# A change to a kernel

A Trainium2 kernel in Tile. Each change is traced through the code before it is run; then its result is given, and at the end why.

## The inputs

From the reference program:

~~~python
D_MODEL = 1024
BATCH = 1
SEQ = 256
DEPTH = 2
GRID_W = 64
D_MIX = D_MODEL
GROUP_W = D_MIX // 4
HEAD_DIM = 64
CONV_A_WIDTH = 31
GQA_HEADS = GROUP_W // HEAD_DIM
GQA_KV_HEADS = 2
CHUNK = 128
SGU_GROUPS = GROUP_W // HEAD_DIM
SGU_GROUP_DIM = GROUP_W // SGU_GROUPS
MLA_HEADS = GROUP_W // HEAD_DIM
MLA_Q_LORA = 3 * D_MODEL // 16
MLA_KV_LORA = D_MODEL // 8
MLA_NOPE = 64
MLA_ROPE = 32
MLA_V = GROUP_W // MLA_HEADS
Q_BLOCK = 128
ROPE_THETA = 10000.0
D_FF = 2816
FFN_CONV_WIDTH = 3
DEEPNORM_ALPHA = (2 * DEPTH) ** 0.25
DEEPNORM_BETA = (8 * DEPTH) ** -0.25
LN_EPS = 1e-5
RMS_EPS = 1e-6
SPLIT_SIZES = (2 * GROUP_W,
               GQA_HEADS * HEAD_DIM,
               GQA_KV_HEADS * HEAD_DIM,
               GQA_KV_HEADS * HEAD_DIM,
               2 * GROUP_W,
               MLA_Q_LORA,
               MLA_KV_LORA,
               MLA_ROPE)
D_IN_PROJ = sum(SPLIT_SIZES)
FFN_RESIDUAL = 0.5
SSD_HEADS = 16
SSD_HEAD_DIM = 64
SSD_GROUPS = 2
BLOCK = 128
def setup_inputs(seed=0):
    out = dict(first_inputs(seed))
    for name, value in second_inputs(seed + 1).items():
        if name != "x":
            out[name + "_2"] = value
    return out
def setup_inputs(seed=0):
    import zlib
    import numpy as np
    out = dict(_drawn_inputs(seed))
    spreads = {}
    factors = {'conv_a_b': 6.826,
     'ln_a_g': 8.0,
     'ln_a_b': 8.0,
     'qk_norm_q': 8.0,
     'qk_norm_k': 8.0,
     'sgu_ln_g': 8.0,
     'sgu_ln_b': 8.0,
     'sgu_b': 8.0,
     'mla_q_norm': 8.0,
     'mla_kv_norm': 8.0,
     'ffn_conv_b': 5.047,
     'mem_norm_2': 7.318,
     'mem_knorm_2': 8.0,
     'ssd_conv_b_2': 3.876,
     'attn_bqkv_2': 4.558,
     'attn_qnorm_2': 7.924,
     'attn_knorm_2': 8.0,
     'attn_sinks_2': 117.503,
     'attn_bo_2': 4.145,
     'xattn_norm_2': 8.0,
     'xattn_qnorm_2': 8.0}
    for name, (base, spread) in spreads.items():
        noise = np.random.default_rng([zlib.crc32(name.encode()), seed]).standard_normal(out[name].shape)
        drawn = base * np.exp(spread * noise) if base else spread * noise
        out[name] = __import__('jax').numpy.asarray(drawn.astype(out[name].dtype))
    for name, factor in factors.items():
        out[name] = (out[name] * factor).astype(out[name].dtype)
    return out
~~~

## The kernel

This version passes the check below. Parts that the changes do not touch are left out, as marked.

~~~python
import math
from contextlib import ExitStack
import numpy as np
import concourse.bass as bass
import concourse.tile as tile
from concourse import mybir
F32 = mybir.dt.float32
F32R = mybir.dt.float32r
AF = mybir.ActivationFunctionType
ALU = mybir.AluOpType
AX = mybir.AxisListType
PSUM = bass.MemoryType.PSUM
P = 128
T = 256
D = 1024
DFF = 2816
NBLK = DFF // P
ALPHA = 4 ** 0.25
LN_EPS = 1e-5
RMS_EPS = 1e-6
BIG = float(2.0 ** 100)
CUT = 512
MIX1 = "D0 A0 D1 A1 Q0 v16 Q1 U d1 S0 v18 b1 S1 d0 c b0 o3 a v28 o2"
# ... lines 24 to 30 stand in the diff
XOFF = (48, 48, 0, 48, 0, 0, 48, 48, 0, 0, 48, 48, 0)
WIN_A, WIN_D, WIN_Q, WIN_SV, WIN_U = 0, 4096, 6912, 11008, 13056
BR1 = dict(g6=(0, 384), gcq=(384, 576), gckv=(576, 704), svg=(704, 960), svb=(960, 1216))
BR1_N = 1216
BR_SSD = dict(dtb=(0, 16), alog=(16, 32), dsk=(32, 48))
BR_SWA = dict(gq=(0, 64), gk=(64, 128), sink=(128, 144))
CK = dict(ident=(0, 128), triu=(128, 256), neg=(256, 384), cb=(384, 512), sb=(512, 640),
          cd=(640, 704), sd=(704, 768), corr=(768, 832))
CK_N = 832
PP = {}
_o = 0
for _n, _w in (("caw", 2 * 2 * 31), ("cab", 4), ("lag", 4), ("lab", 4), ("fcw", 2 * 44 * 3),
               ("fcb", 2 * 44), ("scw", 12 * 4), ("scb", 12), ("psc", 8)):
    PP[_n] = (_o, _o + _w)
    _o += _w
PP_N = _o
SECT = None
class Kern:
    def __init__(self, tc, ctx, a, out):
        self.tc, self.nc, self.a, self.out = tc, tc.nc, a, out
        self.ctx = ctx
# ... lines 52 to 54 left out
        self.wraw = sb("wraw", 3)
        self.whi = sb("whi", 4)
        self.wlo = sb("wlo", 4)
        self.wk = sb("wk", 2)
# ... lines 59 to 63 left out
        for t in range(2):
            x = self.cp.tile([P, D], F32, name=f"x{t}")
            nc.sync.dma_start(out=x, in_=a["x"][t * P:(t + 1) * P, :])
            self.x.append(x)
# ... lines 68 to 79 left out
    def p1(self, n, i):
        s, e = PP[n]
        return self.pp[:, s + i:s + i + 1]
    def bank(self, tag, shape, bufs=None):
        return self.ps.tile(shape, F32, name=tag, tag=tag, bufs=bufs or {"acc": 4, "up": 2, "tr": 2}[tag])
    def load(self, src, n, cut=CUT):
        nc = self.nc
        k = src.shape[0]
        r = self.wraw.tile([P, 2048], F32, name="wr", tag="wr")[:k, :n]
        nc.sync.dma_start(out=r, in_=src)
        h = self.whi.tile([P, 2048 + 64], F32R, name="wh", tag="wh")[:k, HIGH:HIGH + n]
        l = self.wlo.tile([P, 2048], F32R, name="wl", tag="wl")[:k, :n]
        for c in range(0, n, cut):
            s = slice(c, min(n, c + cut))
# ... lines 94 to 96 left out
    def shifted(self, pool, k, name, bufs=1, by=HIGH):
        t = pool.tile([P, k * T + 64], F32R, name=name, tag=name, bufs=bufs)
        return t[:, by:by + k * T].rearrange("p (k t) -> p k t", k=k)
    def loadk(self, src, k, n, cut=CUT):
        h, l = self.load(src, k * n, cut)
        return h.rearrange("p (k n) -> p k n", k=k), l.rearrange("p (k n) -> p k n", k=k)
# ... lines 103 to 105 left out
    def defer(self, key, cols, fn):
        if cols:
            self.pending.append([key, cols, fn])
        else:
            fn()
    def settle(self, key):
        for p in [p for p in self.pending if p[0] == key]:
            self.pending.remove(p)
            with self.tc.issue_after(self.last):
                p[2]()
    def passed(self, cols):
# ... lines 117 to 119 left out
        for p in due:
            self.pending.remove(p)
            with self.tc.issue_after(self.last):
                self.fence = p[2](), 30
    def product(self, *args, **kw):
        if self.fence is None:
            m = self.nc.tensor.matmul(*args, **kw)
        else:
            ins, n = self.fence
            self.fence = (ins, n - 1) if n > 1 else None
            with self.tc.issue_after(ins):
                m = self.nc.tensor.matmul(*args, **kw)
        self.last = m.ins
        return m
    def mm3(self, out, sh, sl, mh, ml, first, last):
# ... lines 135 to 137 left out
        mm(out, sl, mh, start=False, stop=last)
        self.passed(3 * math.prod(mh.shape[1:]))
    def mmb(self, out, t, wp, c0, c1, part=range(8)):
        self.settle(("x", t))
        xh, xl = self.xT
        s = slice(t * P, (t + 1) * P)
        n = 8 // len(wp)
        for kk in part:
            (h, l), k = wp[kk // n], kk % n
            self.mm3(out, xh[:, kk, s], xl[:, kk, s], h[:, k, c0:c1], l[:, k, c0:c1], kk == 0, kk == 7)
# ... lines 148 to 172 left out
        g = (pool or self.wk).tile([P, D], F32, name="gb", tag="gb", bufs=2)
        self.nc.sync.dma_start(out=g, in_=src.to_broadcast([P, D]))
        return g
    def ln_stats(self, src, width):
        nc = self.nc
        nb = (width + 511) // 512
        st = self.wk.tile([P, 2, 6], F32, name="bst", tag="bst", bufs=3)
        mv = self.wk.tile([P, 2], F32, name="mv", tag="mv", bufs=3)
        for i in range(nb):
            nc.vector.bn_stats(out=st[:, i, :], in_=src[:, i * 512:min(width, (i + 1) * 512)])
        nc.vector.bn_aggr(out=mv, in_=st[:, :nb, :])
# ... lines 184 to 191 left out
    def transposes(self, src, n, dst_h, dst_l, w=P, rows=P):
        pt = self.bank("tr", [P, 4, P])
        for k in range(n):
            last = self.nc.tensor.transpose(pt[:w, k, :], src[:, k * w:(k + 1) * w], self.ident)
        self.split(pt[:w, :n, :], dst_h, dst_l)
        return last.ins
    def to_xT(self, src, n, t):
        s = slice(t * P, (t + 1) * P)
        return self.transposes(src, 4, self.xT[0][:, n * 4:n * 4 + 4, s], self.xT[1][:, n * 4:n * 4 + 4, s])
    def norm_ln(self, t, g, b, xT=True, late=(0, 0)):
        nc, x = self.nc, self.x[t]
        m, r = self.ln_stats(x, D)
        for n in range(2):
            s = slice(n * 512, (n + 1) * 512)
            nc.vector.scalar_tensor_tensor(out=x[:, s], in0=x[:, s], scalar=m, in1=g[:, s], op0=ALU.subtract, op1=ALU.mult)
            nc.vector.scalar_tensor_tensor(out=x[:, s], in0=x[:, s], scalar=r, in1=b[:, s], op0=ALU.mult, op1=ALU.add)
            if xT:
                self.defer(("x", t), late[t], lambda n=n, s=s: self.to_xT(x[:, s], n, t))
    def norm_rms(self, t, g, src=None, late=LATE_RMS):
        nc, x = self.nc, (self.x[t] if src is None else src)
        ss = self.wk.tile([P, 40], F32, name="ss", tag="ss", bufs=3)
        for n in range(2):
            j = self.wk.tile([P, 512], F32, name="jk", tag="jk", bufs=1)
            nc.scalar.activation(out=j, in_=x[:, n * 512:(n + 1) * 512], func=AF.Square, accum_out=ss[:, n:n + 1])
        nc.vector.tensor_tensor(out=ss[:, 2:3], in0=ss[:, 0:1], in1=ss[:, 1:2], op=ALU.add)
        r = self.rstd(ss[:, 2:3], 1, 1.0 / D, RMS_EPS)
        for n in range(2):
            s = slice(n * 512, (n + 1) * 512)
            xn = self.wk.tile([P, 512], F32, name="xn", tag="xn", bufs=2)
# ... lines 221 to 233 stand in the diff
                for n in range(2):
                    c = slice(n * 512, (n + 1) * 512)
                    for k in range(2):
                        self.mm3(acc[t][n], oh[:, kb + k, s], ol[:, kb + k, s], wh[:, k, c], wl[:, k, c],
                                 first and k == 0, last and k == 1)
        return piece, acc
    def project(self, oh, ol, wsrc, order, early, fin):
        piece, acc = self.projector(wsrc, len(order))
        for j in order[:early]:
            piece(j, oh, ol, 2 * j)
        for t in range(2):
            for j in order[early:]:
                piece(j, oh, ol, 2 * j, (t,))
            fin(t, acc[t])
    def residual(self, t, acc, mode):
        nc = self.nc
        for n in range(2):
            x = self.x[t][:, n * 512:(n + 1) * 512]
            if mode == "alpha":
                nc.vector.scalar_tensor_tensor(out=x, in0=x, scalar=ALPHA, in1=acc[n], op0=ALU.mult, op1=ALU.add)
            elif mode == "half":
                nc.vector.scalar_tensor_tensor(out=x, in0=acc[n], scalar=0.5, in1=x, op0=ALU.mult, op1=ALU.add)
            else:
                nc.vector.tensor_tensor(out=x, in0=acc[n], in1=x, op=ALU.add)
    def finisher(self, mode, post, last=False):
        def fin(t, acc):
            self.residual(t, acc, mode)
            if t == 0 and not last:
# ... lines 262 to 264 left out
    def ffn(self, wi, wo, conv, fin, nj=11, tail=3, nf=2, between=None):
        nc, tc = self.nc, self.tc
        with tc.tile_pool(name="ffn", bufs=2) as fp:
# ... lines 268 to 275 left out
            def evac(b, pu):
# ... lines 277 to 282 left out
                else:
                    y = fp.tile([P, 2, T], F32, name="y", tag="y", bufs=2)
                    for h in range(2):
                        ch = conv * 44 + h * 22 + b
                        w = lambda i: self.p1("fcw", ch * 3 + i)
                        nc.scalar.activation(out=y[:, h], in_=pu[:, h], func=AF.Identity, scale=w(1), bias=self.p1("fcb", ch))
# ... lines 289 to 296 left out
            def first():
                ws = [self.loadk(wi[:, b * 2048:(b + 1) * 2048], 8, 256) for b in range(nf)]
                us = {}
                pus = [self.bank("acc", [P, 2, T]) for b in range(nf)]
                for t in range(2):
                    for b in range(nf):
                        pt = self.bank("up", [P, 512])
                        self.mmb(pt[:, :256], t, [ws[b]], 0, 256)
# ... lines 305 to 316 left out
            def up(b):
                w = self.loadk(wi[:, b * 2048:(b + 1) * 2048], 8, 256, 1024 if b > 5 else CUT)
                pu = [self.bank(tag, [P, 2, T]) for tag in ("up", "tr")]
# ... lines 320 to 323 left out
            acc = [[self.bank("acc", [P, 512]) for n in range(2)] for t in range(2)]
            WD = {}
            def downw(j):
                WD[j] = self.loadk(wo[:, j * 2048:(j + 1) * 2048], 2, 1024, 1024)
            def down(j, t):
                gh, gl = G[j]
                wh, wl = WD[j]
                s = slice(t * P, (t + 1) * P)
                for n in range(2):
                    c = slice(n * 512, (n + 1) * 512)
                    for k in range(2):
                        self.mm3(acc[t][n], gh[:, k, s], gl[:, k, s], wh[:, k, c], wl[:, k, c], j == 0 and k == 0, j == nj - 1 and k == 1)
            for j in range(1, nj):
                for b in (2 * j, 2 * j + 1):
                    if b >= nf:
                        up(b)
# ... lines 340 to 345 left out
            for t in range(2):
                for j in range(nj - tail, nj):
                    down(j, t)
                fin(t, acc[t])
    def softmax(self, sp, sc, nh, w, scale, ri):
        nc = self.nc
        st = sp.tile([P, 4, 2], F32, name="sm", tag="sm", bufs=4)
        nc.vector.reduce_max(out=st[:, 0, :nh], in_=sc[:, :nh, :w], axis=AX.X)
        nc.vector.tensor_scalar(out=st[:, 1, :nh], in0=st[:, 0, :nh], scalar1=-scale, scalar2=None, op0=ALU.mult)
        pr = sp.tile([P, 2, T], F32, name="pr", tag="w2", bufs=6)
        for h in range(nh):
            nc.scalar.activation(out=pr[:, h, :w], in_=sc[:, h, :w], func=AF.Exp, scale=scale, bias=st[:, 1, h:h + 1], accum_out=st[:, 2, h:h + 1])
        nc.vector.reciprocal(out=ri, in_=st[:, 2, :nh])
        return pr
    def rope(self, sp, src, nh, q, C, S, out):
        nc = self.nc
        w = 4 * q
        m1 = sp.tile([P, 384], F32, name="m1", tag="w15", bufs=6)[:, :nh * w]
        m2 = sp.tile([P, 384], F32, name="m2", tag="w15", bufs=6)[:, :nh * w]
        bc = lambda t: t.unsqueeze(1).to_broadcast([P, nh, w])
        nc.vector.tensor_tensor(out=m1.rearrange("p (n w) -> p n w", n=nh), in0=src, in1=bc(C), op=ALU.mult)
        s5 = src.rearrange("p n (a b q) -> p n a b q", a=2, b=2)
        m5 = m2.rearrange("p (n a b q) -> p n a b q", n=nh, a=2, b=2)
        t5 = bc(S).rearrange("p n (a b q) -> p n a b q", a=2, b=2)
        for b in range(2):
            nc.vector.tensor_tensor(out=m5[:, :, :, b, :], in0=s5[:, :, :, 1 - b, :], in1=t5[:, :, :, b, :], op=ALU.mult)
        nc.vector.tensor_tensor(out=out, in0=m1.rearrange("p (n w) -> p n w", n=nh), in1=m2.rearrange("p (n w) -> p n w", n=nh), op=ALU.add)
    def mixer1(self, l, fin):
# ... lines 374 to 376 left out
        with tc.tile_pool(name="mx", bufs=1) as sp:
# ... lines 378 to 385 left out
            oh = self.shifted(sp, 8, "oh")
            ol = sp.tile([P, 8, T], F32R, name="ol", tag="ol")
# ... lines 388 to 390 left out
            wA = [self.loadk(win[:, WIN_A + i * 2048:WIN_A + (i + 1) * 2048], 4, 512) for i in range(2)]
            def gated(t):
                pa = self.bank("acc", [P, 512])
                self.mmb(pa, t, wA, 0, 512)
                sg = sp.tile([P, 256], F32, name="sig", tag="w1", bufs=6)
# ... lines 396 to 401 left out
            ca = sp.tile([P, 2, T], F32, name="ca", tag="w2", bufs=6)
            taps = [(b, k) for k in range(31) for b in range(2)]
            def conv(n):
                for b, k in taps[:n]:
                    w = self.p1("caw", (l * 2 + b) * 31 + k)
                    if k == 0:
                        nc.vector.tensor_scalar(out=ca[:, b], in0=aT[:, b, 0:T], scalar1=w, scalar2=self.p1("cab", l * 2 + b), op0=ALU.mult, op1=ALU.add)
# ... lines 409 to 411 left out
            def conv_norm():
                conv(len(taps))
                oa = sp.tile([P, 2, T], F32, name="oa", tag="w2", bufs=6)
                for t in range(2):
                    ts_ = slice(t * P, (t + 1) * P)
                    pt = self.bank("tr", [P, 4, P])
                    for b in range(2):
                        tr(pt[:, b, :], ca[:, b, ts_], self.ident)
                    pv = pt[:, :2, :].rearrange("p a b -> p (a b)")
                    m, r = self.ln_stats(pv, 256)
                    xa = sp.tile([P, 256], F32, name="xa", tag="w1", bufs=6)
# ... lines 423 to 426 left out
                    for b in range(2):
                        nc.scalar.activation(out=oa[:, b, ts_], in_=pt2[:, b, :], func=AF.Silu, scale=self.p1("lag", l * 2 + b), bias=self.p1("lab", l * 2 + b))
                    self.split(oa[:, :, ts_], oh[:, 0:2, ts_], ol[:, 0:2, ts_])
# ... lines 430 to 432 left out
            wl = {}
            def latent(t):
                if t == 0:
                    wl["D"] = [self.loadk(win[:, WIN_D + i * 1408:WIN_D + (i + 1) * 1408], 4, 352) for i in range(2)]
                pd = self.bank("acc", [P, 512])
                self.mmb(pd[:, :352], t, wl["D"], 0, 352)
# ... lines 439 to 458 left out
                if t == 0:
                    wl["uq"] = self.loadk(a["w_uq"][l], 2, 384)
                    wl["ukv"] = self.load(a["w_ukv"][l], 512)
                pq = self.bank("up", [P, 512])
                for k in range(2):
                    self.mm3(pq[:, :384], ch[:96, k, :], cl[:96, k, :], wl["uq"][0][:, k, :], wl["uq"][1][:, k, :], k == 0, k == 1)
                pk = self.bank("up", [P, 512])
                self.mm3(pk, ch[:, 2, :], cl[:, 2, :], *wl["ukv"], True, True)
                qf = sp.tile([P, 4, 96], F32, name="qf", tag="w15", bufs=6)
                kf = sp.tile([P, 4, 96], F32, name="kf", tag="w15", bufs=6)
                q3 = pq[:, :384].rearrange("p (n w) -> p n w", n=4)
                k3 = pk.rearrange("p (n w) -> p n w", n=4)
                nc.scalar.copy(qf[:, :, :64], q3[:, :, :64])
                self.rope(sp, q3[:, :, 64:], 4, 8, cd, sd, qf[:, :, 64:])
# ... lines 473 to 482 left out
            def grouped(t):
                if t == 0:
                    wl["Q"] = [self.loadk(win[:, WIN_Q + i * 2048:WIN_Q + (i + 1) * 2048], 4, 512) for i in range(2)]
                pq = self.bank("acc", [P, 512])
                self.mmb(pq, t, wl["Q"], 0, 512)
                jk = sp.tile([P, 384], F32, name="jk1", tag="w15", bufs=6)
                nc.scalar.activation(out=jk, in_=pq[:, :384], func=AF.Square)
# ... lines 490 to 493 left out
                nc.vector.tensor_tensor(out=xn, in0=pq[:, :384].rearrange("p (n w) -> p n w", n=6), in1=bro("g6").rearrange("p (n w) -> p n w", n=6), op=ALU.mult)
                nc.scalar.copy(vb[t], pq[:, 384:])
# ... lines 496 to 499 left out
                q2 = qk.rearrange("p n w -> p (n w)")
                for k in range(3):
                    tr(pt[:, k, :], q2[:, k * P:(k + 1) * P], self.ident)
                nc.scalar.copy(qkT[:, :, t * P:(t + 1) * P], pt[:, :3, :])
            def attend(scores, vget, scale, kb, qt):
                qs = slice(qt * P, (qt + 1) * P)
                po = self.bank("up", [P, 512])
                ri = sp.tile([P, 4], F32, name="ri", tag="ri", bufs=2)
                scs = [self.bank("acc", [P, 2, T]) for u in range(2)]
                for m in range(2):
                    for u in range(2):
                        lh, rh = scores(u, m, qs)
                        nc.tensor.matmul(scs[u][:, m, :], lh, rh, start=True, stop=True)
                for u in range(2):
                    pr = self.softmax(sp, scs[u], 2, T, scale, ri[:, 2 * u:2 * u + 2])
                    pt = self.bank("tr", [P, 4, P])
                    for m in range(2):
                        for kt in range(2):
                            tr(pt[:, m * 2 + kt, :], pr[:, m, kt * P:(kt + 1) * P], self.ident)
                    pT = sp.tile([P, 4, P], F32, name="pT", tag="w2", bufs=6)
                    nc.scalar.copy(pT, pt)
                    for m in range(2):
                        for kt in range(2):
                            nc.tensor.matmul(po[:, (2 * u + m) * 64:(2 * u + m + 1) * 64], pT[:, m * 2 + kt, :], vget(u, m, kt), start=kt == 0, stop=kt == 1)
                ot = sp.tile([P, 4, 64], F32, name="ot", tag="w1", bufs=6)
                nc.vector.tensor_tensor(out=ot, in0=po[:, :256].rearrange("p (n w) -> p n w", n=4), in1=ri.unsqueeze(2).to_broadcast([P, 4, 64]), op=ALU.mult)
                self.transposes(ot.rearrange("p n w -> p (n w)"), 2, oh[:, kb:kb + 2, qs], ol[:, kb:kb + 2, qs])
            def att_d(qt):
                attend(lambda u, m, qs: (qTd[:, 2 * u + m, qs], kTd[:, 2 * u + m, :]),
                       lambda u, m, kt: vd[kt][:, 2 * u + m, :], 96 ** -0.5, 6, qt)
            def att_b(qt):
                attend(lambda u, m, qs: (qkT[u * 64:(u + 1) * 64, m, qs], qkT[u * 64:(u + 1) * 64, 2, :]),
                       lambda u, m, kt: vb[kt][:, u * 64:(u + 1) * 64], 64 ** -0.5, 2, qt)
            svn = {}
            def gate(t):
                if t == 0:
                    wl["S"] = self.loadk(win[:, WIN_SV:WIN_SV + 2048], 8, 256)
                pv = self.bank("acc", [P, 512])
                self.mmb(pv[:, :256], t, [wl["S"]], 0, 256)
                sv = sp.tile([P, 256], F32, name=f"sv{t}", tag="w1", bufs=6)
# ... lines 540 to 544 left out
            uT = sp.tile([P, 2, T], F32, name="uT", tag="w2", bufs=6)
            def gated_u():
                wU = self.loadk(win[:, WIN_U:WIN_U + 2048], 8, 256)
                pu = self.bank("up", [P, 2, T])
# ... lines 549 to 551 left out
            def spatial():
                pc = self.bank("up", [P, 2, T])
                oc = sp.tile([P, 2, T], F32, name="oc", tag="w2", bufs=6)
                for t in range(2):
                    ts_ = slice(t * P, (t + 1) * P)
                    for g in range(4):
                        nc.tensor.matmul(pc[(g % 2) * 64:(g % 2) * 64 + 64, g // 2, ts_], svn[t][:, g * 64:(g + 1) * 64], sgw[:, g, :], start=True, stop=True)
                    nc.vector.tensor_tensor(out=oc[:, :, ts_], in0=pc[:, :, ts_], in1=sgb, op=ALU.add)
                nc.vector.tensor_tensor(out=oc, in0=oc, in1=uT, op=ALU.mult)
                self.split(oc, oh[:, 4:6, :], ol[:, 4:6, :])
            fn = dict(A=gated, v=conv, a=lambda _: conv_norm(), D=latent, Q=grouped, d=att_d, b=att_b, S=gate,
                      U=lambda _: gated_u(), c=lambda _: spatial())
            proj = []
            def out(j, tiles=(0, 1)):
                if not proj:
                    proj.extend(self.projector(wout, 4))
                proj[0](j, oh, ol, 2 * j, tiles)
            fn["o"] = out
            for step in MIX1.split():
                fn[step[0]](int(step[1:] or 0))
# ... lines 572 to 575 left out
    def memory(self):
# ... lines 577 to 579 left out
        with tc.tile_pool(name="mem", bufs=1) as sp:
# ... lines 581 to 584 left out
            for t in range(2):
                m = sp.tile([P, D], F32, name=f"m{t}")
                nc.sync.dma_start(out=m, in_=a["mem"][t * P:(t + 1) * P, :])
                self.norm_rms(t, g, src=m, late=(0, 0))
            for n in range(4):
                w = [self.loadk(a["mem_wkv"][:, n * 4096 + i * 2048:n * 4096 + (i + 1) * 2048], 4, 512) for i in range(2)]
                for t in range(2):
                    pm = self.bank("acc", [P, 512])
                    self.mmb(pm, t, w, 0, 512)
                    v = sp.tile([P, 512], F32, name="mv", tag="mv", bufs=3)
                    if n < 2:
# ... lines 596 to 604 left out
                        kt = sp.tile([P, 4, P], F32, name="kt", tag="kt", bufs=2)
                        nc.scalar.copy(kt, pt)
                        nc.scalar.dma_start(out=self.memk[:, n * 4:n * 4 + 4, t * P:(t + 1) * P], in_=kt)
# ... lines 608 to 610 left out
    def xattn(self, i_, fin):
        nc, tc, a = self.nc, self.tc, self.a
        with tc.tile_pool(name="xa", bufs=1) as sp:
# ... lines 614 to 617 left out
            oh = self.shifted(sp, 8, "oh")
            ol = sp.tile([P, 8, T], F32R, name="ol")
            wq = a["xattn_wq"][i_]
            w = {}
            def query_a(i):
                t, n = i % 2, i // 2
                if n not in w:
                    w[n] = [self.loadk(wq[:, n * 4096 + k * 2048:n * 4096 + (k + 1) * 2048], 4, 512) for k in range(2)]
                held["p", i] = self.bank("acc", [P, 512])
                self.mmb(held["p", i], t, w[n], 0, 512, range(4))
            def query(i):
                t, n = i % 2, i // 2
                pq = held.pop(("p", i))
                self.mmb(pq, t, w[n], 0, 512, range(4, 8))
                ss = sp.tile([P, 2], F32, name="xs", tag="xs", bufs=2)
                qn = sp.tile([P, 512], F32, name="qn", tag="qn", bufs=2)
                for h in range(2):
                    nc.scalar.activation(out=qn[:, h * T:(h + 1) * T], in_=pq[:, h * T:(h + 1) * T], func=AF.Square, scale=1.0 / 16, accum_out=ss[:, h:h + 1])
                r = self.rstd(ss, 2, 1.0, RMS_EPS)
                for h in range(2):
                    nc.vector.scalar_tensor_tensor(out=qn[:, h * T:(h + 1) * T], in0=pq[:, h * T:(h + 1) * T], scalar=r[:, h:h + 1], in1=gq, op0=ALU.mult, op1=ALU.mult)
                held["q", i] = qn
            def query_t(i):
                t, n = i % 2, i // 2
                ts_ = slice(t * P, (t + 1) * P)
                self.transposes(held.pop(("q", i)), 4, qh[:, n * 4:n * 4 + 4, ts_], ql[:, n * 4:n * 4 + 4, ts_])
            kv, held = [], {}
            def scores(i):
                t, n = i % 2, i // 2
                if not kv:
                    kv.append(self.loadk(self.memk.rearrange("p a b -> p (a b)"), 8, T))
                    kv.append(self.loadk(self.memv.rearrange("p a b -> p (a b)"), 2, D))
                mk = kv[0]
                ts_ = slice(t * P, (t + 1) * P)
                sc = self.bank("up", [P, 2, T])
                for h in range(2):
                    for k in range(2):
                        b = n * 4 + h * 2 + k
                        self.mm3(sc[:, h], qh[:, b, ts_], ql[:, b, ts_], mk[0][:, b, :], mk[1][:, b, :], k == 0, k == 1)
                rr = sp.tile([P, 2], F32, name="ri", tag="ri", bufs=4)
                held["s", i] = self.softmax(sp, sc, 2, T, 1.0 / 16, rr), rr
            def weights_t(i):
                pr, rr = held.pop(("s", i))
                ph = sp.tile([P, 4, P], F32R, name="ph", tag="ph", bufs=2)
                pl = sp.tile([P, 4, P], F32R, name="pl", tag="pl", bufs=2)
                self.transposes(pr.rearrange("p a b -> p (a b)"), 4, ph, pl)
                held["w", i] = ph, pl, rr
            def values(i):
                n = i // 2
                mv = kv[1]
                ph, pl, rr = held.pop(("w", i))
                po = self.bank("acc", [P, 2, T])
                for h in range(2):
                    c = slice((2 * n + h) * T, (2 * n + h + 1) * T)
                    for k in range(2):
                        self.mm3(po[:, h], ph[:, h * 2 + k, :], pl[:, h * 2 + k, :], mv[0][:, k, c], mv[1][:, k, c], k == 0, k == 1)
                ot = sp.tile([P, 2, T], F32, name="ot", tag="ot", bufs=2)
                nc.vector.tensor_tensor(out=ot, in0=po, in1=rr.unsqueeze(2).to_broadcast([P, 2, T]), op=ALU.mult)
                held["o", i] = ot
            def values_t(i):
                t, n = i % 2, i // 2
                ts_ = slice(t * P, (t + 1) * P)
                ot = held.pop(("o", i))
                self.transposes(ot.rearrange("p a b -> p (a b)"), 4, oh[:, n * 4:n * 4 + 4, ts_], ol[:, n * 4:n * 4 + 4, ts_])
            proj, cnt = [], [0, 0]
            def out(i):
                if not proj:
                    proj.extend(self.projector(a["xattn_wo"][i_], 4))
                proj[0](i // 2, oh, ol, i // 2 * 2, (i % 2,))
# ... lines 687 to 689 left out
            fn = dict(q=query_a, Q=query, t=query_t, s=scores, T=weights_t, b=values, c=values_t, o=out)
            for step in XA.split():
                fn[step[0]](int(step[1:]))
    def ssd(self, fin):
# ... lines 694 to 699 left out
        with tc.tile_pool(name="sd", bufs=1) as sp:
# ... lines 701 to 717 left out
            def gate_z(i):
                n, t = i // 2, i % 2
                if t == 0:
                    sz[n] = k4("sz")
                    zw[n] = [self.loadk(win[:, Z + n * 4096 + k * 2048:Z + n * 4096 + (k + 1) * 2048], 4, 512) for k in range(2)]
                pz = self.bank("acc", [P, 512])
                self.mmb(pz, t, zw[n], 0, 512)
                nc.scalar.activation(out=sz[n][:, t], in_=pz, func=AF.Silu)
            f = lambda n: sp.tile([P, 2, 16], F32, name=n)
            xd, e, q, s2, dt, adt, nac = f("xd"), f("e"), f("q"), f("s2"), f("dt"), f("adt"), f("nac")
# ... lines 728 to 731 left out
            def steps(_):
                pw = self.bank("up", [P, 2, T])
                self.mmw(pw[:16], self.loadk(win[:, DT:DT + 128], 8, 16), 0, 16)
# ... lines 735 to 748 left out
                V.tensor_tensor(out=s2, in0=e, in1=e, op=ALU.mult)
                V.tensor_scalar(out=q, in0=s2, scalar1=1.0 / 19, scalar2=None, op0=ALU.mult)
                for k in (17, 15, 13, 11, 9, 7, 5, 3):
                    V.scalar_tensor_tensor(out=q, in0=q, scalar=1.0 / k, in1=s2, op0=ALU.add, op1=ALU.mult)
# ... lines 753 to 756 left out
                pa = self.bank("up", [P, 2, P])
# ... lines 758 to 766 left out
            def conv(pu, ch, out):
                y = sp.tile([P, T], F32, name="cy", tag="cy", bufs=2)
                w = lambda k: self.p1("scw", ch * 4 + k)
                nc.scalar.activation(out=y, in_=pu, func=AF.Identity, scale=w(3), bias=self.p1("scb", ch))
# ... lines 771 to 773 left out
            def xbc(i, out):
                w = self.loadk(win[:, XBC + i * 2048:XBC + (i + 1) * 2048], 8, 256)
                pu = self.bank("up", [P, 2, T])
# ... lines 777 to 780 left out
            CT = sp.tile([P, 2, T], F32, name="CT")
# ... lines 782 to 784 left out
            def bmat(_):
# ... lines 786 to 791 left out
                for g in range(2):
                    for c in range(2):
                        s = slice(c * P, (c + 1) * P)
# ... lines 795 to 797 left out
            def xpart(i):
# ... lines 799 to 806 left out
                s = slice((i % 2) * 256, (i % 2 + 1) * 256)
                nc.scalar.copy(xs[i // 2][:, :, s], pt.rearrange("p t b n -> p t (b n)"))
            def decays(g):
                Es = []
                dte = sp.tile([P, 8], F32, name="dte", tag="dte", bufs=2)
                for q4 in range(2):
                    E = k4("E").rearrange("p a (b c) -> p (a b) c", b=2).rearrange("p j (c l) -> p j c l", c=2)
                    for jp in range(2):
                        pa = self.bank("tr", [P, 2, 2, P])
                        for jj in range(2):
                            j = g * 8 + q4 * 4 + jp * 2 + jj
# ... lines 818 to 822 left out
                        for jj in range(2):
                            j = g * 8 + q4 * 4 + jp * 2 + jj
                            for c in range(2):
                                nc.scalar.activation(out=E[:, jp * 2 + jj, c, :], in_=pa[:, jj, c, :], func=AF.Exp, bias=nac[:, c, j:j + 1])
                    nc.vector.tensor_copy(dte[:, q4 * 4:q4 * 4 + 4].unsqueeze(2), E[:, :, 0, P - 1:P])
                    for c in range(2):
                        nc.vector.tensor_tensor(out=E[:, :, c, :], in0=E[:, :, c, :], in1=cb[:, g, c, :].unsqueeze(1).to_broadcast([P, 4, P]), op=ALU.mult)
                    Es.append(E)
                dec[g] = Es, dte
            def core(g):
                Es, dte = dec.pop(g)
                gs = slice(g * 512, (g + 1) * 512)
# ... lines 835 to 842 left out
                st = f2("st").rearrange("p a b -> p (a b)")
                nc.scalar.copy(st, pst)
                pyo = self.bank("tr", [P, 512])
                nc.tensor.matmul(pyo, CT[:, g, P:], st, start=True, stop=True)
# ... lines 847 to 851 left out
                for t in range(2):
                    py = self.bank("up", [P, 512])
# ... lines 854 to 863 left out
                    s = slice(t * P, (t + 1) * P)
# ... lines 865 to 869 left out
            def pool(g):
                w = self.loadk(win[:, POOL + g * 2048:POOL + (g + 1) * 2048], 8, 256)
                pu = self.bank("up", [P, 2, T])
# ... lines 873 to 889 left out
            def pool_out(g):
                mh, ml = pooled.pop(g)
                pw = [v.rearrange("p (k n) -> p k n", k=2) for v in self.load(a["pool_w"][:, g * 512:(g + 1) * 512], 512)]
                po = self.bank("up", [P, 2, T])
                for b in range(2):
                    for k in range(2):
                        c = slice(b * P, (b + 1) * P)
                        self.mm3(po[:, b], pw[0][:, k, c], pw[1][:, k, c], mh[:, k], ml[:, k], k == 0, k == 1)
                ph, pl = r2("ph"), r2("pl")
                for b in range(2):
                    sc = self.p1("psc", 2 * g + b)
                    nc.scalar.activation(out=ph[:, b, :], in_=po[:, b], func=AF.Identity, scale=sc)
                    nc.vector.scalar_tensor_tensor(out=pl[:, b, :], in0=po[:, b], scalar=sc, in1=ph[:, b, :].bitcast(F32), op0=ALU.mult, op1=ALU.subtract)
# ... lines 903 to 912 left out
            fn = dict(z=gate_z, t=steps, C=lambda _: xbc(5, CT), B=bmat, x=xpart, e=decays, y=core, p=pool, w=pool_out, o=out)
            for step in SSD.split():
                fn[step[0]](int(step[1:] or 0))
            left = [int(v) for v in SSD_OUT]
            for t in range(2):
                for i in left:
                    out(i, (t,))
                fin(t, proj[1][t])
    def swa(self, fin):
        nc, tc, a = self.nc, self.tc, self.a
        tr = nc.tensor.transpose
        with tc.tile_pool(name="sw", bufs=1) as sp:
            br = sp.tile([P, 144], F32, name="br")
            nc.scalar.dma_start(out=br, in_=a["br_swa"].to_broadcast([P, 144]))
            gq, gk, sink = br[:, 0:64], br[:, 64:128], br[:, 128:144]
            nc.vector.tensor_scalar(out=gq, in0=gq, scalar1=0.125, scalar2=None, op0=ALU.mult)
            bq = sp.tile([P, 1536], F32, name="bq")
            nc.scalar.dma_start(out=bq, in_=a["attn_bqkv"].to_broadcast([P, 1536]))
            ali = sp.tile([P, 16, T], F32, name="ali")
            nc.scalar.dma_start(out=ali, in_=a["alibi"])
            bo = self.gain(a["attn_bo_2"])
            qT = sp.tile([P, 8, T], F32, name="qT")
            kT = sp.tile([P, 2, T], F32, name="kT")
            v = [sp.tile([P, 256], F32, name=f"v{t}") for t in range(2)]
# ... lines 937 to 950 stand in the diff
                if gi == 0:
                    nc.scalar.copy(v[t], x[:, 256:])
                x3 = x[:, :nh * 64].rearrange("p (n w) -> p n w", n=nh)
                jk = self.wk.tile([P, 512], F32, name="jk", tag="jk", bufs=1)
                nc.scalar.activation(out=jk[:, :nh * 64], in_=x[:, :nh * 64], func=AF.Square)
                ss = sp.tile([P, 8], F32, name="ss", tag="ss", bufs=2)
                nc.vector.reduce_sum(out=ss[:, :nh], in_=jk[:, :nh * 64].rearrange("p (n w) -> p n w", n=nh), axis=AX.X)
                g = (gk if gi == 0 else gq).unsqueeze(1).to_broadcast([P, nh, 64])
# ... lines 959 to 988 stand in the diff
                        nc.vector.tensor_tensor_reduce(out=S[:, m, :w], in0=scs[u][:, m, :w], in1=ali[:, h, T - w:], scale=1.0, scalar=sink[:, h:h + 1], op0=ALU.add, op1=ALU.max, accum_out=st[:, 0, sl[m]:sl[m] + 1])
                    for m in range(2):
                        k = sl[m]
                        h = heads[b * 8 + k]
# ... lines 993 to 1014 stand in the diff
                    proj.extend(self.projector(a["attn_wo"], 4))
                    with tc.issue_after(last[0].ins):
                        for t in range(2):
                            nc.vector.tensor_tensor(out=self.x[t], in0=self.x[t], in1=bo, op=ALU.add)
                proj[0](i // 2, oh, ol, i // 2 * 2, (i % 2,))
                cnt[i % 2] += 1
# ... lines 1021 to 1029 stand in the diff
        def ln_post(gn, bn, *idx, xT=True, late=(0, 0)):
            g = K.gain(a[gn][idx[0]:idx[0] + 1] if idx else a[gn])
            b = K.gain(a[bn][idx[0]:idx[0] + 1] if idx else a[bn])
            return lambda t: K.norm_ln(t, g, b, xT, late)
        def rms_post(gn, i, pool=None, late=LATE_RMS):
            g = K.gain(a[gn][i:i + 1], pool)
            return lambda t: K.norm_rms(t, g, late=late)
        def store(t):
            K.nc.sync.dma_start(out=out[t * P:(t + 1) * P, :], in_=K.x[t])
        K.memory()
        post = ln_post("ln_in_g", "ln_in_b")
        K.new_xT()
        for t in range(2):
            post(t)
        cx = ExitStack()
        for l in range(2):
            K.mixer1(l, K.finisher("alpha", ln_post("ln_mix_g", "ln_mix_b", l)))
            if l == 0:
                post = ln_post("ln_ffn_g", "ln_ffn_b", l, late=LATE_LN)
            else:
                ln = ln_post("ln_ffn_g", "ln_ffn_b", l, xT=False)
# ... lines 1051 to 1053 left out
        for i in range(2):
            K.ffn(a["ffn1_wi"][i], a["ffn1_wo"][i], None, K.finisher("half", rms_post("mix_norm_2", i)),
                  **({} if i else dict(nf=4, between=lambda: rp(1))))
# ... lines 1057 to 1095 left out
def _constants():
# ... lines 1097 to 1099 left out
    put = lambda n, v: ck.__setitem__((slice(None), slice(*CK[n])), v)
# ... lines 1101 to 1116 left out
def pack(inp):
# ... lines 1118 to 1138 left out
    st = lambda f, w: np.stack([f(w[l]) for l in range(w.shape[0])])
    o["w_in"] = st(_pack_in, inp["w_in"])
# ... lines 1141 to 1144 left out
    o["w_out"] = st(_pack_down, inp["w_out"])
    o["ffn_w_up"] = st(_pack_up, inp["ffn_w_up"])
    o["ffn_w_down"] = st(_pack_down, inp["ffn_w_down"])
    for i in (1, 2):
        o[f"ffn{i}_wi"] = st(_pack_up, inp[f"ffn{i}_wi_2"])
        o[f"ffn{i}_wo"] = st(_pack_down, inp[f"ffn{i}_wo_2"])
# ... lines 1151 to 1161 left out
    o["attn_wqkv"] = _cat(_group(w, 1024, 1536) + _group(w, 0, 512) + _group(w, 512, 1024))
    o["attn_bqkv"] = inp["attn_bqkv_2"][:, perm]
    o["attn_wo"] = _pack_down(inp["attn_wo_2"][0][perm[:1024]])
    o["xattn_wq"] = st(lambda w: _cat(_group(w, 0, 512) + _group(w, 512, 1024)), inp["xattn_wq_2"])
    o["xattn_wo"] = st(_pack_down, inp["xattn_wo_2"])
# ... lines 1167 to 1178 left out
~~~

## The check

Each version is built for the chip and then run in the instruction-level simulator with its race detector on. The run must end, and the outputs must be finite and agree with the reference within bounds. A version can fail by a data race, a semaphore race, a deadlock, NaN or inf, wrong values, a read of memory that it has not written, or a refusal by the build. The simulator fills memory that was never written with NaN and refuses most reads of bytes that still belong to an earlier tile. Tile gives a tile its slot at its first write; tiles of one tag take their slots in the order in which the code first writes them, while other ready work may be reordered; a deadlock over slots is found when the kernel is built. The race detector takes semaphore waits and drains, with what follows from them, as order. Queue order serves between TensorE's matmuls and transposes, except in the row-tile case below; on another engine it does not order a compute instruction's write after an earlier compute instruction's read, whatever the distance. It also counts as data races, when nothing orders them, two engines on one PSUM bank and 32-partition quadrant, reads included; two matmuls from different row tiles of one tiling mode into one bank and quadrant; and two Pool instructions in which different Q7 cores both read or both write the same 16 partitions, the cores being counted from each operand's start partition. A wait on an engine's compute instruction covers its earlier compute instructions. Most reads of SBUF or PSUM bytes last written under another tensor's name are refused, padding included.

## Change 1, to the kernel above

~~~diff
--- before.py
+++ after.py
@@ -24,7 +24,8 @@
 MIX1_OUT = (1, 0)
 SSD = "z0 t z1 C p0 z2 x0 B x2 x1 p1 e0 x3 w0 w1 y0 z3 o4 o5 e1 p2 p3 o0 o1 w3 y1 w2 o7"
 SSD_OUT = (6, 2, 3)
-SWA = "q2 q0 q3 q4 a0 q1 a2 a1 q5 a3 a4 o0 a6 a7 a5 o2 o3 o4 o5 o7 o6 o1"
+SWA = ("q2 Q2 q0 Q0 t2 q4 Q4 t0 q3 s0 Q3 t4 s1 q1 p0 s2 w0 Q1 p1 t3 w1 s3 x0 q5 p2 Q5 w2 t1 p3 s4 w3 o0 s5 x1 t5 "
+       "p4 o2 w4 s6 p5 o4 w5 s7 p6 o6 w6 p7 x2 w7 o1 x3 o3 o5 o7")
 XA = "q2 Q2 q0 Q0 t2 q1 Q1 t0 q3 s2 t1 Q3 s0 T2 s1 b2 t3 T0 c2 s3 b0 T1 o4 b1 c0 T3 o6 b3 c1 o0 c3 o1 o2 o3 o5 o7"
 LATE_RMS, LATE_LN, LATE_BOTH = (10600, 10600), (12400, 0), (18500, 1)
 HIGH = 48
@@ -221,13 +222,14 @@
             nc.vector.scalar_tensor_tensor(out=xn, in0=x[:, s], scalar=r[:, 0:1], in1=g[:, s], op0=ALU.mult, op1=ALU.mult)
             self.defer(("x", t), late[t], lambda n=n, xn=xn: self.to_xT(xn, n, t))
     def projector(self, wsrc, nk):
-        acc = [[self.bank("acc", [P, 512]) for n in range(2)] for t in range(2)]
+        acc = [None, None]
         w, cnt = {}, [0, 0]
         def piece(j, oh, ol, kb, tiles=(0, 1)):
             if j not in w:
                 w[j] = self.loadk(wsrc[:, j * 2048:(j + 1) * 2048], 2, 1024)
             wh, wl = w[j]
             for t in tiles:
+                acc[t] = acc[t] or [self.bank("acc", [P, 512]) for n in range(2)]
                 s = slice(t * P, (t + 1) * P)
                 first, last = cnt[t] == 0, cnt[t] == nk - 1
                 cnt[t] += 1
@@ -937,14 +939,18 @@
             oh = self.shifted(sp, 8, "oh")
             ol = sp.tile([P, 8, T], F32R, name="ol")
             wl = {}
+            held = {}
+            def qkv_a(i):
+                gi, t = i // 2, i % 2
+                if gi not in wl:
+                    wl[gi] = [self.loadk(a["attn_wqkv"][:, gi * 4096 + k * 2048:gi * 4096 + (k + 1) * 2048], 4, 512) for k in range(2)]
+                held["a", i] = self.bank("acc", [P, 512])
+                self.mmb(held["a", i], t, wl[gi], 0, 512, range(4))
             def qkv(i):
                 gi, t = i // 2, i % 2
                 c0 = (1024, 0, 512)[gi]
-                ts_ = slice(t * P, (t + 1) * P)
-                if t == 0:
-                    wl[gi] = [self.loadk(a["attn_wqkv"][:, gi * 4096 + k * 2048:gi * 4096 + (k + 1) * 2048], 4, 512) for k in range(2)]
-                pq = self.bank("acc", [P, 512])
-                self.mmb(pq, t, wl[gi], 0, 512)
+                pq = held.pop(("a", i))
+                self.mmb(pq, t, wl[gi], 0, 512, range(4, 8))
                 nh = 4 if gi == 0 else 8
                 x = sp.tile([P, 512], F32, name="xq", tag="xq", bufs=2)
                 nc.vector.tensor_tensor(out=x, in0=pq, in1=bq[:, c0:c0 + 512], op=ALU.add)
@@ -959,30 +965,36 @@
                 nc.vector.tensor_tensor(out=x3, in0=x3, in1=g, op=ALU.mult)
                 r = self.rstd(ss[:, :nh], nh, 1.0 / 64, RMS_EPS)
                 nc.vector.tensor_tensor(out=x3, in0=x3, in1=r.unsqueeze(2).to_broadcast([P, nh, 64]), op=ALU.mult)
+                held["q", i] = x
+            def qkv_t(i):
+                gi, t = i // 2, i % 2
+                ts_ = slice(t * P, (t + 1) * P)
+                x = held.pop(("q", i))
                 pt = self.bank("tr", [P, 4, P])
-                for k in range(nh // 2):
+                for k in range(2 if gi == 0 else 4):
                     tr(pt[:, k, :], x[:, k * P:(k + 1) * P], self.ident)
                 if gi == 0:
                     nc.scalar.copy(kT[:, :, ts_], pt[:, :2, :])
                 else:
                     nc.scalar.copy(qT[:, (gi - 1) * 4:(gi - 1) * 4 + 4, ts_], pt)
             heads = [h + o_ for b in (0, 8) for h in range(b, b + 4) for o_ in (0, 4)]
-            acc = {}
-            def attend(i):
+            stat, acc = {}, {}
+            def scores(i):
                 qt, b, ip = i // 4, i // 2 % 2, i % 2
                 qs = slice(qt * P, (qt + 1) * P)
                 w = P * (qt + 1)
                 if ip == 0:
-                    acc[qt, b] = self.bank("up", [P, 8, 64]), sp.tile([P, 4, 8], F32, name="st", tag="st", bufs=2)
-                po, st = acc[qt, b]
+                    stat[qt, b] = sp.tile([P, 4, 8], F32, name="st", tag="st", bufs=3)
+                st = stat[qt, b]
                 scs = [self.bank("acc", [P, 2, T]) for u in range(2)]
                 for m in range(2):
                     for u in range(2):
                         k = b * 4 + ip * 2 + m
                         hs = slice(u * 64, (u + 1) * 64)
                         nc.tensor.matmul(scs[u][:, m, :w], qT[hs, k, qs], kT[hs, b, :w], start=True, stop=True)
+                held["s", i] = []
                 for u in range(2):
-                    S = sp.tile([P, 2, T], F32, name="S", tag="S", bufs=3)
+                    S = sp.tile([P, 2, T], F32, name="S", tag="S", bufs=4)
                     sl = [(ip * 2 + m) * 2 + u for m in range(2)]
                     for m in range(2):
                         h = heads[b * 8 + sl[m]]
@@ -993,22 +1005,37 @@
                         nc.vector.tensor_scalar(out=st[:, 1, k:k + 1], in0=st[:, 0, k:k + 1], scalar1=-1.0, scalar2=None, op0=ALU.mult)
                         nc.scalar.activation(out=S[:, m, :w], in_=S[:, m, :w], func=AF.Exp, bias=st[:, 1, k:k + 1], accum_out=st[:, 2, k:k + 1])
                         nc.scalar.activation(out=st[:, 3, k:k + 1], in_=sink[:, h:h + 1], func=AF.Exp, bias=st[:, 1, k:k + 1])
+                    held["s", i].append(S)
+            def weights_t(i):
+                qt = i // 4
+                held["p", i] = []
+                for S in held.pop(("s", i)):
                     pt = self.bank("tr", [P, 2, 2, P])
                     for m in range(2):
                         for kt in range(qt + 1):
                             tr(pt[:, m, kt, :], S[:, m, kt * P:(kt + 1) * P], self.ident)
                     pT = sp.tile([P, 2, 2, P], F32, name="pT", tag="pT", bufs=2)
                     nc.scalar.copy(pT[:, :, :qt + 1, :], pt[:, :, :qt + 1, :])
+                    held["p", i].append(pT)
+            def values(i):
+                qt, b, ip = i // 4, i // 2 % 2, i % 2
+                if ip == 0:
+                    acc[qt, b] = self.bank("up", [P, 8, 64])
+                po, st = acc[qt, b], stat[qt, b]
+                for u, pT in enumerate(held.pop(("p", i))):
                     kv = 2 * b + u
                     for m in range(2):
                         for kt in range(qt + 1):
-                            nc.tensor.matmul(po[:, sl[m], :], pT[:, m, kt, :], v[kt][:, kv * 64:(kv + 1) * 64], start=kt == 0, stop=kt == qt)
+                            nc.tensor.matmul(po[:, (ip * 2 + m) * 2 + u, :], pT[:, m, kt, :], v[kt][:, kv * 64:(kv + 1) * 64], start=kt == 0, stop=kt == qt)
                 if ip == 1:
                     last[0] = nc.vector.tensor_tensor(out=st[:, 2], in0=st[:, 2], in1=st[:, 3], op=ALU.add)
                     nc.vector.reciprocal(out=st[:, 2], in_=st[:, 2])
                     ot = sp.tile([P, 8, 64], F32, name="ot", tag="ot", bufs=2)
                     nc.vector.tensor_tensor(out=ot, in0=po, in1=st[:, 2].unsqueeze(2).to_broadcast([P, 8, 64]), op=ALU.mult)
-                    self.transposes(ot.rearrange("p n w -> p (n w)"), 4, oh[:, b * 4:b * 4 + 4, qs], ol[:, b * 4:b * 4 + 4, qs])
+                    held["o", qt * 2 + b] = ot
+            def values_t(i):
+                qs, b = slice(i // 2 * P, (i // 2 + 1) * P), i % 2
+                self.transposes(held.pop(("o", i)).rearrange("p n w -> p (n w)"), 4, oh[:, b * 4:b * 4 + 4, qs], ol[:, b * 4:b * 4 + 4, qs])
             proj = []
             def out(i):
                 if not proj:
@@ -1021,9 +1048,15 @@
                 if cnt[i % 2] == 4:
                     fin(i % 2, proj[1][i % 2])
             cnt, last = [0, 0], [None]
-            fn = dict(q=qkv, a=attend, o=out)
+            fn = dict(q=qkv_a, Q=qkv, s=scores, w=values, o=out)
+            late = dict(t=qkv_t, p=weights_t, x=values_t)
             for step in SWA.split():
-                fn[step[0]](int(step[1:]))
+                k, i = step[0], int(step[1:])
+                if k in fn:
+                    fn[k](i)
+                else:
+                    with tc.issue_after(self.last):
+                        late[k](i)
 def build(tc, a, out):
     with ExitStack() as ctx:
         K = Kern(tc, ctx, a, out)
~~~

### Trace

1. The hunks, in order.
- `SWA` string: new steps q, Q, t, s, p, w, x, o; this sets the program order for tags acc (4 slots), up (2), tr (2), wh/wl (4), xq (2), S, st, pT (2), ot (2).
- `projector`: the acc tiles are now made inside `piece`, two per token tile, at its first call.
- `qkv` is split into `qkv_a` (load, `range(4)`) and `qkv` (`range(4, 8)`); the acc tile travels in `held`.
- `qkv_t` takes over the transposes into kT and qT. `attend` becomes `scores`; st bufs goes from 2 to 3 and S bufs from 3 to 4.
- `weights_t`, `values` and `values_t` are split off; pT and ot travel in `held`, po in `acc`, and pT stays at bufs=2.
- The step loop wraps t, p and x in `tc.issue_after(self.last)`.

2. `projector`. `acc` is a list changed in place and returned, so `fin(t, acc[t])` and `proj[1][t]` see the tiles once `piece` has run for t. `project` runs a piece for t before `fin`, and swa calls `fin` at `cnt == 4`. In ssd the `left` pieces come before `fin`. A slot is given at the first write, so the later `tile()` call moves no slot. `first` still comes from `cnt[t] == 0`.

3. Are the `held` keys and the data ready at each step?
- i = 2·gi + t. The order is q2 Q2 t2, q0 Q0 t0, q4 Q4 t4, q3 Q3 t3, q1 Q1 t1, q5 Q5 t5, so each pop follows its store.
- `if gi not in wl` loads gi 1 at q2, gi 0 at q0 and gi 2 at q4.
- s0 and s1 (qt 0, b 0) read qT[0:4] from t2 and kT from t0. Both come earlier.
- s2 and s3 (b 1) read qT[4:8] from t4, which comes earlier.
- s4 and s5 (qt 1, w = 256) need t3 and t1, and t1 stands before s4. s6 and s7 need t5, which stands before s6.
- w0 reads v[0] from Q0. w4 reads v[1] from Q1.
- `held["o", qt*2+b]` is stored by w1, w3, w5 and w7 as keys 0 to 3; x0 to x3 each come after.
- o0 and o2 read oh[0:4] of tile 0 from x0. o4 and o6 read oh[4:8] from x1. o1 and o3 follow x2; o5 and o7 follow x3.
- The index `(ip * 2 + m) * 2 + u` equals the old `sl[m]`.

4. Does the split accumulation survive? `mmb` sets `kk == 0` as first and `kk == 7` as last. Between q3 and Q3 stands s0, and between q1 and Q1 stand p0, s2 and w0. These write other live PSUM tiles, each padded to its own bank, so their `start=True` clears no bits of the held bank. In `po`, each head's group (kt 0 to qt) ends before the next `start`. The Trainium skill, page "PSUM — Partial Sum Buffer", states that such a start clears the written-bits and leaves the data, so finished heads keep their values.

5. Slots of acc (4).
- At s0, q3's tile is live and the scores take 2, for 3 in all.
- At s2, q1's tile is live and the scores take 2. The s1 tiles free after their `tensor_tensor_reduce`, which needs S slots.
- S at s2: p0 has already consumed s0's pair, so s1's pair and s2's pair make 4, equal to `bufs=4`. The same holds at s3 (after p1), s5 (after p3), s6 (after p4) and s7 (after p5).
- o0 takes 2 acc slots and holds them until `fin` at o6. s5, s6 and s7 each need the other 2, freed by the previous scores.
- o1 takes its 2 after s7's reduce. The count never passes 4.

6. Weight slots (wh/wl, 4; each group takes 2).
- gi 1 is loaded at q2 and last read at Q3. gi 0 is loaded at q0 and last read at Q1. Together they fill all 4 slots.
- gi 2 is loaded at q4, and the matmuls of q4 and Q4 stand before q3, Q3, q1 and Q1 in the text. Its tiles need slots that free only after q3, Q3, q1 or Q1.
- Is this a cycle? It is one only if q3/Q3 and q1/Q1 must wait on q4. The acc tiles are first written in code order: q2, q0, q4, q3, s0 (2 tiles), s1 (2 tiles), q1.
- q4's acc tile is first written by `mm3` at kk = 0, which reads `h[:, k]` of gi 2's first piece. That piece is the fifth wh tile.
- The fifth wh tile needs a release of one of the first four. gi 1's first piece (kk 0 to 3) is read by q2 and q3; its second by Q2 and Q3. gi 0's pieces are read by q1 and Q1.
- q3's first matmul is the first write of its acc tile, which must follow the first write of q4's tile. q1's comes later still.
- The ring is: q4's matmul waits on a wh slot, every wh slot waits on q3, Q3, q1 or Q1, and those wait on q4's first write under tag acc.

7. Does the passing order contradict this? It runs q2 q0 q3 q4: gi 1 has its last read at q3, before q4 loads gi 2, so two slots free in time. The new string puts q4 ahead of q3, with both gi 1 and gi 0 still owed a second tile. Five wh tiles would have to be live against `self.whi = sb("whi", 4)` and `self.wlo = sb("wlo", 4)`. The definition of `sb` and lines 94 to 96 of `load` are left out; the printed `tile()` calls in `load` pass no `bufs`. The xattn order fits the same count: q2 Q2 q0 Q0 finishes group 1 before a third pair is loaded. The diff leaves both pools at 4.

8. The remaining tags.
- xq (2): Q2 and Q0 fill it; t2 precedes Q4, t0 precedes Q3, t4 precedes Q1, t3 precedes Q5, and t1 and t5 follow. At most 2 are live.
- pT (2): every p(i) is followed by w(i) before p(i+1), for example p0 w0 p1 w1 and p6 w6 p7 w7, so 2 suffice.
- ot (2): w1 x0, w3 x1, w5 x2 and w7 x3 alternate.
- up (2): po(0,0) is freed at w1 and po(0,1) opens at w2.
- st (3): st(0,0) ends at w1, and st(1,1) opens at s6, after that.
- Output weights: o0, o2, o4 and o6 hold 4 pieces until o1 to o7, after Q5 has freed gi 2. This equals 4.
- `last[0]` is set at w1, before o0 uses it.
- SBUF grows by one S slot (2 KiB) and one st slot (128 bytes); the total cannot be formed from the printed lines.

9. Weighing. Values, keys and the other tags close. The weight ring of step 6 holds on every schedule, because it rests on the slot count and on the fixed first-write order within tag acc. A slot deadlock is found at the build, before any simulation. The forecast is a deadlock: q4's first matmul waits on a fifth wh/wl slot that only q3 or a later step can free.

Verdict before the run: it deadlocks (chance of passing: 5 in 100).

### Result

The version deadlocked.

~~~text
DeadlockException: Deadlock detected!
Tile gb_15021 (needed by I-15022, InstDMACopy from kernel.py::175) is waiting for a slot of tag 'gb' (without tag= or offset=, a tile's tag is its name) of pool 'wk' (bufs=2); all of that tag's slots are held by gb_14073, gb_14085.
Tile wh_14238 (needed by I-14240, InstTensorCopy from kernel.py::95) is waiting for a slot of tag 'wh' (without tag= or offset=, a tile's tag is its name) of pool 'whi' (bufs=4); all of that tag's slots are held by wh_14095, wh_14107, wh_14170, wh_14182.
Tile wr_14704 (needed by I-14705, InstDMACopy from kernel.py::90) is waiting for a slot of tag 'wr' (without tag= or offset=, a tile's tag is its name) of pool 'wraw' (bufs=3); all of that tag's slots are held by wr_14236, wr_14248, wr_14627.
If the tiles on a line above must be live at the same time, raise bufs= for their tag or give some of them another tag.
  line 1208, in kernel: with tile.TileContext(nc) as tc:
~~~

## Trying a fix

Step 6 found this: `wh_14238` is the fifth `wh` tile, the first of group 2, and the four holders, `wh_14095` to `wh_14182`, are groups 1 and 0. The `wr` and `gb` lines are consequences. The step string must finish `Q3` before `q4`; no pool need grow.

~~~diff
--- before.py
+++ after.py
@@ -25,5 +25,5 @@
 SSD = "z0 t z1 C p0 z2 x0 B x2 x1 p1 e0 x3 w0 w1 y0 z3 o4 o5 e1 p2 p3 o0 o1 w3 y1 w2 o7"
 SSD_OUT = (6, 2, 3)
-SWA = ("q2 Q2 q0 Q0 t2 q4 Q4 t0 q3 s0 Q3 t4 s1 q1 p0 s2 w0 Q1 p1 t3 w1 s3 x0 q5 p2 Q5 w2 t1 p3 s4 w3 o0 s5 x1 t5 "
+SWA = ("q2 Q2 q0 Q0 t2 q3 Q3 t0 q4 s0 Q4 t3 s1 q1 p0 t4 s2 w0 Q1 p1 w1 s3 x0 q5 p2 Q5 w2 t1 p3 s4 w3 o0 s5 x1 t5 "
        "p4 o2 w4 s6 p5 o4 w5 s7 p6 o6 w6 p7 x2 w7 o1 x3 o3 o5 o7")
 XA = "q2 Q2 q0 Q0 t2 q1 Q1 t0 q3 s2 t1 Q3 s0 T2 s1 b2 t3 T0 c2 s3 b0 T1 o4 b1 c0 T3 o6 b3 c1 o0 c3 o1 o2 o3 o5 o7"
~~~

Group 1 is last read at `Q3`, so its two slots serve group 2 at `q4`. `t4` still precedes `s2`, the first reader of its half of `qT`. The `xq` order becomes 2, 0, 3, 4, 1, 5, with each slot released before reuse; `acc` peaks at four. The extra `S` and `st` slots add about 2 KiB of SBUF, whose total cannot be formed; that and faults hidden behind the build failure are the remaining risk. Chance of passing: 85 in 100.

The patched version passed the check.

The pass confirms that the new order removes the slot ring; the patched version was not run on a chip. The patch cures the fault and moves `s0` from between `q3` and `Q3` to between `q4` and `Q4`. "must finish `Q3` before `q4`" is too strong: the fifth piece needs only `q3` before `q4`, and the sixth waits only for the matmuls of `Q3`, which write the `acc` tile opened at `q3` and first write no new tile; finishing group 0 first would also do. That the `wr` and `gb` lines are consequences is likely, through left-out lines.

## Why change 1 failed

The settled rule decides: tiles of one tag are first written in code order, and a full tag waits for a release. A load therefore fails when each freeing read stands, in another tag's order, behind a first write that needs the loaded tile. Before the change, "q2 q0 q3 q4" protected these lines: group 1 had its last read before group 2 was loaded, so four pieces sufficed.

On a chip. The build stops while the instructions are being ordered, so no program exists and nothing reaches a chip.

The trace in hindsight. Step 6 decided it. One clause of step 7 is false: in `XA`, "q2 Q2 q0 Q0" does not finish group 1, which is read again at q3 and Q3, and Q3 stands after s2, where `scores` loads the third pair. That order fits 4 slots because group 0 has its last read at Q1, before s2. The verdict does not rest on this clause. Step 7 left open the definition of `sb` and left-out lines of `load`; the message settles that doubt by printing the pool's count. The trace did not predict the 'wr' and 'gb' waits. The patched version keeps pT at bufs=2, S at 4, st at 3 and the lazy `acc[t]`, which supports steps 2, 4, 5 and 8 for its own order, and its pass shows that the SBUF growth left open in step 8 fits; the failing order past q4 was not run.

To carry over. When a change reorders steps that share cached weight tiles, count for each load how many tiles of that tag are still owed a later read, and compare with `bufs`. If the count exceeds it, check whether the freeing reads sit, in another tag's first-write order, behind a write that needs the newly loaded tile.
